# A change to a kernel

A Trainium2 kernel in Tile. Each change is traced through the code before it is run; then its result is given, and at the end why.

## The inputs

From the reference program:

~~~python
D_MODEL = 1024
BATCH = 1
SEQ = 256
DEPTH = 2
N_MIXERS = 2
N_RET_LAYERS = (DEPTH + N_MIXERS - 1) // N_MIXERS
N_SB_LAYERS = DEPTH // N_MIXERS
PLE_DIM = 256
D_FF = 2816
FFN_RES_WEIGHT = 0.5
RET_HEADS = 4
RET_DK = D_MODEL // RET_HEADS
RET_QK = RET_HEADS * RET_DK
RET_DV = 2 * RET_DK
RET_V = RET_HEADS * RET_DV
RET_IN = 2 * RET_QK + 2 * RET_V
RET_CHUNK = 128
ROPE_BASE = 10000.0
GN_EPS = 1e-5
SB_HEADS = 8
SB_DH = D_MODEL // SB_HEADS
SB_WIDTH = SB_HEADS * SB_DH
SB_IN = 3 * SB_WIDTH
SB_BLOCK = 128
N_NORMS = 8
RMS_EPS = 1e-6
CONV_WIDTH = D_MODEL
CONV_K = 3
N_HEADS = 16
HEAD_DIM = D_MODEL // N_HEADS
ATTN_WIDTH = N_HEADS * HEAD_DIM
MOBA_BLOCK = 256
MOBA_TOPK = 3
Q_CHUNK = 64
N_CONV_LAYERS = (DEPTH + 1) // 2
N_ATTN_LAYERS = DEPTH // 2
EPS = 1e-6
NEG = -1e30
_drawn_inputs = setup_inputs
def setup_inputs(seed=0):
    out = dict(first_inputs(seed))
    for name, value in second_inputs(seed + 1).items():
        if name != "x":
            out[name + "_2"] = value
    return out
def setup_inputs(seed=0):
    import zlib
    import numpy as np
    out = dict(_drawn_inputs(seed))
    spreads = {}
    factors = {'norm_g_2': 5.584, 'q_norm_g_2': 8.0, 'k_norm_g_2': 8.0}
    for name, (base, spread) in spreads.items():
        noise = np.random.default_rng([zlib.crc32(name.encode()), seed]).standard_normal(out[name].shape)
        drawn = base * np.exp(spread * noise) if base else spread * noise
        out[name] = __import__('jax').numpy.asarray(drawn.astype(out[name].dtype))
    for name, factor in factors.items():
        out[name] = (out[name] * factor).astype(out[name].dtype)
    return out
~~~

## The kernel

This version passes the check below. Parts that the changes do not touch are left out, as marked.

~~~python
from contextlib import ExitStack
import numpy as np
import concourse.bass as bass
import concourse.tile as tile
from concourse import mybir
from concourse._compat import with_exitstack
F32 = mybir.dt.float32
F32R = mybir.dt.float32r
BF16 = mybir.dt.bfloat16
AF = mybir.ActivationFunctionType
ALU = mybir.AluOpType
AX = mybir.AxisListType
PSUM = bass.MemoryType.PSUM
P = 128
S = 256
D = 1024
KB = D // P
FF = 2816
FC = 256
NCH = FF // FC
# ... lines 21 to 42 left out
class Weights:
# ... lines 44 to 46 left out
        self.raw = []
# ... lines 48 to 58 left out
            raw = self.raw_pool.tile([P, PIECE], F32, name=f"raw{j}", tag="raw", bufs=N_RAW)
# ... lines 60 to 65 left out
        raw = self.raw[j // 2][:, (j % 2) * HALF:(j % 2) * HALF + HALF]
        hi = self.hi_pool.tile([P, HALF], F32R, name=f"hi{j}", tag="hi", bufs=N_HALF)
# ... lines 68 to 96 left out
    def free(self, half):
        self.lag.append((self.clock, half.idx))
    def take(self, n):
        self.taken += 2 * n
        return self.half[self.taken - 2 * n:self.taken]
@with_exitstack
def tile_kernel(ctx, tc, A, stop=99):
# ... lines 104 to 107 left out
    wp_raw = ctx.enter_context(tc.tile_pool(name="wraw", bufs=N_RAW))
    wp_hi = ctx.enter_context(tc.tile_pool(name="whi", bufs=N_HALF))
    wp_lo = ctx.enter_context(tc.tile_pool(name="wlo", bufs=N_HALF))
    hp = ctx.enter_context(tc.tile_pool(name="hp", bufs=1))
    st = ctx.enter_context(tc.tile_pool(name="stat", bufs=6))
    acc = ctx.enter_context(tc.tile_pool(name="acc", bufs=4, space=PSUM))
    mmp = ctx.enter_context(tc.tile_pool(name="mm", bufs=2, space=PSUM))
    trp = ctx.enter_context(tc.tile_pool(name="tr", bufs=2, space=PSUM))
    def proj(w, c0):
        return [
            [(lambda r: r.rearrange("p (k n) -> p k n", k=4),
              w[kh * 512:(kh + 1) * 512, c0:c0 + 512].rearrange("(k p) n -> p k n", p=P))]
            for kh in range(2)
        ]
    def pair(wa, ca, wb, cb):
        return [
            [(lambda r, s=s: r.rearrange("p (k s n) -> p k s n", k=4, s=2)[:, :, s, :],
              w[kh * 512:(kh + 1) * 512, c:c + 256].rearrange("(k p) n -> p k n", p=P))
             for s, (w, c) in enumerate(((wa, ca), (wb, cb)))]
            for kh in range(2)
        ]
    def rows(w, r0):
        return [[(lambda r: r.rearrange("p (k n) -> p k n", k=2),
                  w[r0:r0 + 256, :].rearrange("(k p) n -> p k n", p=P))]]
    specs = []
    def ffn_specs(i, b):
        wg, wu, wd = A["ffn_w_gate"][i, b], A["ffn_w_up"][i, b], A["ffn_w_down"][i, b]
        gu = lambda c: pair(wg, c * FC, wu, c * FC)
        dn = lambda c: rows(wd, c * FC)
        out = gu(0)
        for c in range(1, NCH):
            out += gu(c) + dn(c - 1)
        return out + dn(NCH - 1)
    def ret_specs():
        w, wo = A["ret_w_in"][0], A["ret_w_out"][0]
# ... lines 143 to 152 stand in the diff
        for c in range(0, 1024, 256):
            out += pair(w, c, w, 1024 + c)
        out += proj(w, 2560)
        out += sum((rows(wo, 256 * r) for r in range(4)), [])
        return out
    def ple_specs(i):
        return rows(A["ple_w_proj"][i], 0) + proj(A["ple_w_gate"][i], 0) + proj(A["ple_w_gate"][i], 512)
    def conv_specs():
        w, wo = A["conv_w_in_2"][0], A["conv_w_out_2"][0]
        out = []
        for hf in range(2):
            for blk in (1, 2, 3, 0):
                out += proj(w, 1024 * blk + 512 * hf)
        return out + sum((rows(wo, 256 * r) for r in range(4)), [])
    def moba_specs():
        w, wo = A["attn_w_in_2"][0], A["attn_w_out_2"][0]
        out = proj(w, 3072) + proj(w, 3584) + proj(w, 2048)
        for c in range(0, 1024, 256):
            out += pair(w, c, w, 1024 + c)
        out += proj(w, 2560)
        return out + sum((rows(wo, 256 * r) for r in range(4)), [])
# ... lines 174 to 185 left out
    W = Weights(tc, wp_raw, wp_hi, wp_lo, specs)
# ... lines 187 to 253 left out
    def row_gain(i, n):
        gB = hp.tile([P, D], F32, name=f"gB{i}_{n}", tag="gB")
# ... lines 256 to 261 left out
    def mean_square(src, scale=1.0 / 32.0, name="ms"):
# ... lines 263 to 266 left out
    X = [None, None]
    R = [None, None]
    def prep(t, row):
        xh = hp.tile([P, KB, P], F32R, name=f"xh{t}", tag=f"xh{t}")
        xl = hp.tile([P, KB, P], F32R, name=f"xl{t}", tag=f"xl{t}")
        tr = [trp.tile([P, 4, P], F32, name="trx", tag="tr") for _ in range(2)]
        for kb in range(KB):
            nc.tensor.transpose(tr[kb % 2][:, kb // 2, :], h[t][:, kb * P:(kb + 1) * P], ident)
        split_gain([(xh[:, kb, :], xl[:, kb, :], tr[kb % 2][:, kb // 2, :], GT[:, kb, row:row + 1])
                    for kb in range(KB)])
        ms = mean_square(h[t])
        e = st.tile([P, 1], F32, name="mse", tag="mse")
        nc.gpsimd.tensor_scalar(e, ms, RMS_EPS, None, ALU.add)
        X[t] = (xh, xl)
        R[t] = power(e, name="rstd")
    def split_gain(blocks):
        for hi, lo, src, g in blocks:
            nc.scalar.activation(hi, src, AF.Copy, scale=g)
            nc.vector.scalar_tensor_tensor(lo, src, g, hi.bitcast(F32), ALU.mult, ALU.subtract)
    def mm3(ps, xh, xl, wh, wl, first, last):
        nc.tensor.matmul(ps, xh, wh, start=first, stop=False)
        nc.tensor.matmul(ps, xh, wl, start=False, stop=False)
        nc.tensor.matmul(ps, xl, wh, start=False, stop=last)
    def unit(t, hs, ps=None, kbs=range(KB), hooks=()):
        if ps is None:
            ps = mmp.tile([P, 512], F32, name="mm", tag="mm")
        xh, xl = X[t]
        for kb in kbs:
            p = hs[kb // 2]
            c = slice((kb % 2) * 512, (kb % 2) * 512 + 512)
            mm3(ps, xh[:, kb, :], xl[:, kb, :], p.hi[:, c], p.lo[:, c], kb == 0, kb == KB - 1)
            if t == 1 and kb % 2:
                W.free(p)
            W.tick(3)
            for at, f in hooks:
                if at == kb:
                    f()
        return ps
    def split_copy(dst_h, dst_l, src):
        nc.scalar.activation(dst_h, src, AF.Copy)
# ... lines 307 to 313 stand in the diff
                for k in range(2):
                    yh, yl = lhs(k)
# ... lines 316 to 321 stand in the diff
            return
        for k in range(2):
            yh, yl = lhs(k)
            for hf in range(2):
                nc.tensor.matmul(ac[hf], yh, hs[k].hi[:, cols[hf]], start=first and k == 0, stop=False)
                nc.tensor.matmul(ac[hf], yh, hs[k].lo[:, cols[hf]], start=False, stop=False)
            W.tick(4)
            for hf in range(2):
                nc.tensor.matmul(ac[hf], yl, hs[k].hi[:, cols[hf]], start=False, stop=False)
            if free:
                W.free(hs[k])
            W.tick(2)
    def add_normed(t, src, gB, weight):
        ms, sg = [], []
        for hf in range(2):
            ms.append(mean_square(src[hf], scale=1.0 / (32.0 * weight), name=f"pms{hf}"))
            s = hp.tile([P, 512], F32, name="post", tag="post", bufs=2)
            nc.vector.tensor_tensor(s, src[hf], gB[:, hf * 512:hf * 512 + 512], ALU.mult)
            sg.append(s)
        e = st.tile([P, 1], F32, name="pmse", tag="pmse")
        nc.gpsimd.tensor_scalar(e, ms[0], ms[1], RMS_EPS / weight ** 2, ALU.add, ALU.add)
        r = power(e, name="prstd")
        for hf in range(2):
            c = slice(hf * 512, hf * 512 + 512)
            nc.vector.scalar_tensor_tensor(h[t][:, c], sg[hf], r, h[t][:, c], ALU.mult, ALU.add)
    def ffn(i, b, gB, nxt, emb=None):
        row = i * 8 + 4 * b
        with tc.tile_pool(name="ffn", bufs=2) as fp:
            gup, dnp, hid, hT, mms = {}, {}, {}, {}, {}
            accs = [new_acc(), new_acc()]
            if emb is not None:
                ple_load(emb, fp)
            def GU(c, t, kbs=range(KB), hooks=()):
                if c not in gup:
                    gup[c] = W.take(2)
                ps = mms[t] = unit(t, gup[c], None if kbs[0] == 0 else mms[t], kbs, hooks)
                if kbs[-1] != KB - 1:
                    return
                sg = fp.tile([P, FC], F32, name="sg", tag="sg")
                nc.scalar.activation(sg, ps[:, 0:FC], AF.Silu, scale=R[t])
                hd = fp.tile([P, FC], F32, name="hid", tag="hid", bufs=4)
                nc.vector.scalar_tensor_tensor(hd, ps[:, FC:2 * FC], R[t], sg, ALU.mult, ALU.mult)
                hid[c, t] = hd
                idle()
            def T(c, ts):
                n = len(ts)
                tr = trp.tile([P, 2 * n, P], F32, name="trh", tag="tr")
                for m, t in enumerate(ts):
                    for k in range(2):
                        nc.tensor.transpose(tr[:, 2 * m + k, :], hid[c, t][:, k * P:(k + 1) * P], ident)
                hh = fp.tile([P, 4, P], F32R, name="hh", tag="hh", bufs=2)
                hl = fp.tile([P, 4, P], F32R, name="hl", tag="hl", bufs=2)
# ... lines 374 to 385 stand in the diff
            for c in range(1, L):
                if c == 6 and emb is not None:
                    ple_prep()
                GU(c, 0)
# ... lines 390 to 409 stand in the diff
    def retention(gB, nxt):
        row = 2
        with tc.tile_pool(name="ret", bufs=1) as rp:
# ... lines 413 to 418 left out
            accs = [new_acc(), new_acc()]
            cr, sr = [None, None], [None, None]
            rot, qk = {}, {}
            V, G, Y, YT = {}, {}, {}, {}
            def rope_scale(t):
                cr[t] = rp.tile([P, P], F32, name=f"cr{t}")
                sr[t] = rp.tile([P, P], F32, name=f"sr{t}")
                nc.vector.tensor_scalar(cr[t], cosT[:, t, :], R[t], None, ALU.mult)
                nc.vector.tensor_scalar(sr[t], sinT[:, t, :], R[t], None, ALU.mult)
            def QK(hd, t, pieces, hooks=()):
                ps = unit(t, pieces, hooks=hooks)
                if hd == 0:
                    rope_scale(t)
                pv = ps.rearrange("p (s n) -> p s n", s=4)
                a = rp.tile([P, 2, 2, P], F32, name="ra", tag="ra", bufs=2)
                b = rp.tile([P, 2, 2, P], F32, name="rb", tag="rb")
                cb = cr[t].rearrange("p (o n) -> p o n", o=1).broadcast_to([P, 4, P])
                sb = sr[t].rearrange("p (o n) -> p o n", o=1).broadcast_to([P, 4, P])
                nc.vector.tensor_tensor(a.rearrange("p x s n -> p (x s) n"), pv, cb, ALU.mult)
                nc.vector.tensor_tensor(b.rearrange("p x s n -> p (x s) n"), pv, sb, ALU.mult)
                nc.vector.tensor_tensor(a[:, :, 0, :], a[:, :, 0, :], b[:, :, 1, :], ALU.subtract)
                nc.vector.tensor_tensor(a[:, :, 1, :], a[:, :, 1, :], b[:, :, 0, :], ALU.add)
                rot[t] = a
            def QKT(hd, t):
                if t == 0:
                    qk[hd] = (rp.tile([P, 4, S], F32R, name="qkh", tag="qkh"),
                              rp.tile([P, 4, S], F32R, name="qkl", tag="qkl"))
                tr = trp.tile([P, 4, P], F32, name="trq", tag="tr")
                for k in range(4):
                    nc.tensor.transpose(tr[:, k, :], rot[t][:, k // 2, k % 2, :], ident)
                c = slice(t * P, t * P + P)
                split_copy(qk[hd][0][:, :, c], qk[hd][1][:, :, c], tr)
            def VU(hd, t, pieces):
                ps = unit(t, pieces)
                vh = rp.tile([P, 512], F32R, name=f"vh{t}", tag=f"vh{t}")
                vl = rp.tile([P, 512], F32R, name=f"vl{t}", tag=f"vl{t}")
# ... lines 455 to 462 stand in the diff
            def SC(hd):
                ps = mmp.tile([P, 384], F32, name="sT", tag="mm")
                qh, ql = qk[hd]
                for j, (o, i) in enumerate(((slice(0, 256), slice(0, 256)), (slice(256, 384), slice(128, 256)))):
                    js = slice(j * P, j * P + P)
                    for kb in range(2):
                        mm3(ps[:, o], qh[:, 2 + kb, js], ql[:, 2 + kb, js], qh[:, kb, i], ql[:, kb, i],
                            kb == 0, kb == 1)
                a = rp.tile([P, 384], F32, name="pa", tag="pa")
                ph = rp.tile([P, 384], F32R, name="ph", tag="ph")
                pl = rp.tile([P, 384], F32R, name="pl", tag="pl")
                nc.vector.tensor_tensor(a, ps, decs[hd], ALU.mult)
                nc.scalar.activation(ph, a, AF.Copy)
                nc.vector.tensor_tensor(pl, a, ph.bitcast(F32), ALU.subtract)
                return ph, pl
            def OO(hd, t, pp):
                ps = mmp.tile([P, 512], F32, name="oR", tag="mm")
                ph, pl = pp
                terms = [(0, 0)] if t == 0 else [(128, 0), (256, 1)]
                for n, (c, j) in enumerate(terms):
                    mm3(ps, ph[:, c:c + P], pl[:, c:c + P], V[j][0], V[j][1], n == 0, n == len(terms) - 1)
                bs = st.tile([P, 6], F32, name="bs", tag="bs")
                mv = st.tile([P, 2], F32, name="mv", tag="mv")
                nc.vector.bn_stats(bs, ps)
                nc.vector.bn_aggr(mv, bs)
                e = st.tile([P, 1], F32, name="gne", tag="gne")
                nc.gpsimd.tensor_scalar(e, mv[:, 1:2], GN_EPS, None, ALU.add)
                r = power(e, name="gnr")
                y = rp.tile([P, 512], F32, name="y", tag="y", bufs=2)
                nc.vector.scalar_tensor_tensor(y, ps, mv[:, 0:1], G[t], ALU.subtract, ALU.mult)
                nc.scalar.activation(y, y, AF.Copy, scale=r)
                Y[t] = y
            def YTr(hd, t):
                tr = [trp.tile([P, 2, P], F32, name="try", tag="tr") for _ in range(2)]
                for k in range(4):
                    nc.tensor.transpose(tr[k % 2][:, k // 2, :], Y[t][:, k * P:(k + 1) * P], ident)
                yh = rp.tile([P, 4, P], F32R, name=f"yh{t}", tag=f"yh{t}")
                yl = rp.tile([P, 4, P], F32R, name=f"yl{t}", tag=f"yl{t}")
                gain = lambda kk: GT[:, kk % 8, 21 + kk // 8:22 + kk // 8]
# ... lines 502 to 545 stand in the diff
        with tc.tile_pool(name="ple", bufs=1) as pp:
            wpp = W.take(1)
            accs = [new_acc(), new_acc()]
            def E(t):
                hh, hl = pT[t]
                out_mm(accs[t], lambda k: (hh[:, k, :], hl[:, k, :]), wpp, True, True, t == 1)
            p0, p1 = W.take(2), W.take(2)
            gm = [pp.tile([P, D], F32, name=f"gm{t}") for t in range(2)]
            def G(t, hf, p, hooks=()):
                ps = unit(t, p, hooks=hooks)
                sg = pp.tile([P, 512], F32, name="sig", tag="sig", bufs=2)
                nc.scalar.activation(sg, ps, AF.Sigmoid, scale=R[t])
                nc.vector.tensor_tensor(gm[t][:, hf * 512:hf * 512 + 512], sg, accs[t][hf], ALU.mult)
            E(0)
            G(0, 0, p0, [(5, lambda: prep(1, row))])
            E(1)
# ... lines 562 to 569 stand in the diff
            pn = fp.tile([P, S], F32, name="pn", tag="pn")
            nc.gpsimd.dma_start(pn, A["p"][i, 0, t * P:(t + 1) * P, :])
            pns[t] = pn
# ... lines 573 to 582 left out
    def stick(gB, nxt):
        row = 10
        with tc.tile_pool(name="sb", bufs=1) as sp:
            msk = sp.tile([P, 384], F32, name="msk")
            nc.gpsimd.dma_start(msk, A["sbmask"])
            V = [None, None]
            qk, nat = {}, {}
            Y = [(sp.tile([P, 4, S], F32R, name="yh"), sp.tile([P, 4, S], F32R, name="yl"))]
            scale = 128.0 ** -0.5
            def VU(t, p, hooks=()):
                ps = unit(t, p, hooks=hooks)
                vh = sp.tile([P, 512], F32R, name=f"vh{t}", tag=f"vh{t}", bufs=1)
                vl = sp.tile([P, 512], F32R, name=f"vl{t}", tag=f"vl{t}", bufs=1)
                nc.scalar.activation(vh, ps, AF.Copy, scale=R[t])
                nc.vector.scalar_tensor_tensor(vl, ps, R[t], vh.bitcast(F32), ALU.mult, ALU.subtract)
                V[t] = (vh, vl)
            def QK(t, p, hooks=()):
                ps = unit(t, p, hooks=hooks)
                n = sp.tile([P, 512], F32, name="qkn", tag="qkn", bufs=2)
                nc.vector.tensor_scalar(n[:, 0:256], ps[:, 0:256], R[t], scale, ALU.mult, ALU.mult)
                nc.scalar.activation(n[:, 256:512], ps[:, 256:512], AF.Copy, scale=R[t])
                nat[t] = n
            def QKT(t):
                if t == 0:
                    qk[0] = (sp.tile([P, 4, S], F32R, name="qkh", tag="qkh"),
                             sp.tile([P, 4, S], F32R, name="qkl", tag="qkl"))
                tr = trp.tile([P, 4, P], F32, name="trq", tag="tr")
                for k in range(4):
                    nc.tensor.transpose(tr[:, k, :], nat[t][:, k * P:(k + 1) * P], ident)
                c = slice(t * P, t * P + P)
                split_copy(qk[0][0][:, :, c], qk[0][1][:, :, c], tr)
            def Z(k):
                qh, ql = qk[0]
                ps = acc.tile([P, 384], F32, name="zT", tag="acc")
                for j, (o, i) in enumerate(((slice(0, 256), slice(0, 256)), (slice(256, 384), slice(128, 256)))):
                    js = slice(j * P, j * P + P)
                    mm3(ps[:, o], qh[:, 2 + k, js], ql[:, 2 + k, js], qh[:, k, i], ql[:, k, i], True, True)
                zm = sp.tile([P, 384], F32, name="zm", tag="zm", bufs=2)
                nc.vector.tensor_tensor(zm, ps, msk, ALU.add)
                ab = sp.tile([P, 384], F32, name="ab", tag="ab", bufs=2)
                nc.scalar.activation(ab, zm, AF.Abs)
                nc.scalar.activation(ab, ab, AF.Exp, scale=-1.0)
                nc.scalar.activation(ab, ab, AF.Ln, bias=1.0)
                nc.vector.scalar_tensor_tensor(ab, zm, 0.0, ab, ALU.max, ALU.add)
                sh = sp.tile([P, 384], F32R, name="sh", tag="sh", bufs=4)
                sl = sp.tile([P, 384], F32R, name="sl", tag="sl", bufs=4)
                nc.scalar.activation(sh, ab, AF.Copy)
                nc.vector.tensor_tensor(sl, ab, sh.bitcast(F32), ALU.subtract)
                return zm, sh, sl
            def RC(zz):
                zm, sh, sl = zz
                ps = acc.tile([P, 384], F32, name="rT", tag="acc")
                nc.tensor.matmul(ps, tri[:, 0, :], sh, start=True, stop=False)
                nc.tensor.matmul(ps, tri[:, 0, :], sl, start=False, stop=False)
                nc.tensor.matmul(ps[:, 128:256], tri[:, 1, :], sh[:, 256:384], start=False, stop=False)
                nc.tensor.matmul(ps[:, 128:256], tri[:, 1, :], sl[:, 256:384], start=False, stop=True)
                a = zm
                nc.vector.tensor_tensor(a, zm, ps, ALU.subtract)
                nc.scalar.activation(a, a, AF.Exp)
                ah = sp.tile([P, 384], F32R, name="ah", tag="sh", bufs=4)
                al = sp.tile([P, 384], F32R, name="al", tag="sl", bufs=4)
                nc.scalar.activation(ah, a, AF.Copy)
                nc.vector.tensor_tensor(al, a, ah.bitcast(F32), ALU.subtract)
                return ah, al
            def OT(hd, aa):
                ah, al = aa
                ps = acc.tile([P, S], F32, name="oT", tag="acc")
                c = slice((hd % 4) * P, (hd % 4) * P + P)
                for j, (o, i) in enumerate(((slice(0, 256), slice(0, 256)), (slice(128, 256), slice(256, 384)))):
                    vh, vl = V[j]
                    nc.tensor.matmul(ps[:, o], vh[:, c], ah[:, i], start=j == 0, stop=False)
                    nc.tensor.matmul(ps[:, o], vh[:, c], al[:, i], start=False, stop=False)
                    nc.tensor.matmul(ps[:, o], vl[:, c], ah[:, i], start=False, stop=j == 1)
                split_copy(Y[hd // 4][0][:, hd % 4, :], Y[hd // 4][1][:, hd % 4, :], ps)
            live = {}
            def qkt(f=None):
                QKT(0)
# ... lines 660 to 666 stand in the diff
            def ot(pair):
                for n, q in enumerate(live.pop(pair)):
                    OT(2 * pair + n, q)
            def do(*steps):
                return lambda: [f(*a) for f, *a in steps]
            p = W.take(2)
            VU(0, p, [(5, lambda: prep(1, row))])
            VU(1, p)
            p = W.take(2)
# ... lines 676 to 694 stand in the diff
            Y = [(cv.tile([P, 4, S], F32R, name="yh"), cv.tile([P, 4, S], F32R, name="yl"))]
            un, bn, cs, zs = {}, {}, {}, {}
            for hf in range(2):
                uT = cv.tile([P, 4, S + 2], F32, name="uT", tag="uT", bufs=2)
                nc.gpsimd.memset(uT[:, :, 0:2], 0.0)
                for n, blk in enumerate("cxzb"):
                    p = W.take(2)
                    for t in range(2):
                        first = hf == 0 and n == 0 and t == 0
                        ps = unit(t, p, hooks=[(5, lambda: prep(1, row))] if first else ())
                        if blk == "c":
                            cs[t] = cv.tile([P, 512], F32, name=f"cs{t}", tag=f"cs{t}")
                            nc.scalar.activation(cs[t], ps, AF.Copy, scale=R[t])
                        elif blk == "x":
                            un[t] = cv.tile([P, 512], F32, name=f"un{t}", tag=f"un{t}")
                            nc.vector.scalar_tensor_tensor(un[t], ps, R[t], cs[t], ALU.mult, ALU.mult)
                        elif blk == "z":
                            zs[t] = cv.tile([P, 512], F32, name=f"zs{t}", tag=f"zs{t}")
                            nc.scalar.activation(zs[t], ps, AF.Silu, scale=R[t])
# ... lines 714 to 717 left out
                        else:
                            bn[t] = cv.tile([P, 512], F32, name=f"bn{t}", tag=f"bn{t}")
                            nc.vector.scalar_tensor_tensor(bn[t], ps, R[t], zs[t], ALU.mult, ALU.mult)
                if hf:
                    Y.append(tuple(hp.tile([P, 4, S], F32R, name=f"y{n}", tag=f"x{n}1") for n in "hl"))
                cT = cv.tile([P, 4, S], F32, name="cT", tag="cT")
                for k in range(4):
                    kb = 4 * hf + k
                    nc.vector.tensor_scalar(cT[:, k, :], uT[:, k, 0:S], GT[:, kb, 18:19], None, ALU.mult)
                    for j in (1, 2):
                        nc.vector.scalar_tensor_tensor(
                            cT[:, k, :], uT[:, k, j:S + j], GT[:, kb, 18 + j:19 + j], cT[:, k, :],
                            ALU.mult, ALU.add)
                for t in range(2):
# ... lines 732 to 735 left out
                    c = slice(t * P, t * P + P)
                    nc.vector.tensor_tensor(yc, cT[:, :, c], tr, ALU.mult)
                    yh, yl = (y[:, :, c] for y in Y[hf])
                    nc.scalar.activation(yh, yc, AF.Copy)
                    nc.vector.tensor_tensor(yl, yc, yh.bitcast(F32), ALU.subtract)
            project_out(Y, nxt)
    def project_out(Y, nxt, gB=None, hooks={}):
        accs = [new_acc(), new_acc()]
        n = 0
        hs = W.take(4)
        order = [(0, 0), (1, 0), (0, 1), (1, 1)]
        for t, q in order:
            c = slice(t * P, t * P + P)
# ... lines 749 to 761 stand in the diff
                for hf in range(2):
                    cc = slice(hf * 512, hf * 512 + 512)
                    nc.vector.tensor_tensor(h[t][:, cc], h[t][:, cc], accs[t][hf], ALU.add)
                    if nxt is None:
                        nc.sync.dma_start(out[0, t * P:(t + 1) * P, cc], h[t][:, cc])
    def moba():
        row = 17
        with tc.tile_pool(name="mb", bufs=1) as mp:
            nd = mp.tile([P, 384], F32, name="nd")
            nc.gpsimd.dma_start(nd, A["ndist"])
            Y = [(mp.tile([P, 4, S], F32R, name="yh"), mp.tile([P, 4, S], F32R, name="yl"))]
            sz = [mp.tile([P, D], F32, name=f"sz{t}") for t in range(2)]
            V = [None, None]
            qk, nat = {}, {}
            def ZU(t, hf, p, hooks=()):
                ps = unit(t, p, hooks=hooks)
                nc.scalar.activation(sz[t][:, hf * 512:hf * 512 + 512], ps, AF.Silu, scale=R[t])
            def VU(t, p, hooks=()):
                ps = unit(t, p, hooks=hooks)
                vh = mp.tile([P, 512], F32R, name=f"vh{t}", tag=f"vh{t}")
                vl = mp.tile([P, 512], F32R, name=f"vl{t}", tag=f"vl{t}")
                nc.scalar.activation(vh, ps, AF.Copy, scale=R[t])
                nc.vector.scalar_tensor_tensor(vl, ps, R[t], vh.bitcast(F32), ALU.mult, ALU.subtract)
                V[t] = (vh, vl)
            def QK(t, p, hooks=()):
                ps = unit(t, p, hooks=hooks)
                n = mp.tile([P, 8, 64], F32, name="qkn", tag="qkn", bufs=3)
                nc.scalar.activation(n, ps.rearrange("p (h d) -> p h d", h=8), AF.Copy, scale=R[t])
                sq = mp.tile([P, 8, 64], F32, name="sq", tag="qkn", bufs=3)
                nc.scalar.activation(sq, n, AF.Square, scale=0.125)
                m = st.tile([P, 8], F32, name="hms", tag="hms")
                nc.vector.tensor_reduce(m, sq, AX.X, ALU.add)
                nc.gpsimd.tensor_scalar(m, m, RMS_EPS, None, ALU.add)
                f = power(m, n=8, name="hr")
                nc.vector.tensor_tensor(
                    n, n, f.rearrange("p (h o) -> p h o", o=1).broadcast_to([P, 8, 64]), ALU.mult)
                nat[t] = n.rearrange("p h d -> p (h d)")
            def QKT(t):
                if t == 0:
                    qk[0] = (mp.tile([P, 4, S], F32R, name="qkh", tag="qkh"),
                             mp.tile([P, 4, S], F32R, name="qkl", tag="qkl"))
                tr = [trp.tile([P, 2, P], F32, name="trq", tag="tr") for _ in range(2)]
                for k in (0, 2, 1, 3):
                    nc.tensor.transpose(tr[k // 2][:, k % 2, :], nat[t][:, k * P:(k + 1) * P], ident)
                c = slice(t * P, t * P + P)
                split_gain([(qk[0][0][:, 2 * s:2 * s + 2, c], qk[0][1][:, 2 * s:2 * s + 2, c], tr[s], qkg[:, s:s + 1])
                            for s in range(2)])
            def SC(hd):
                k = hd % 4
                r = slice(64 * (k % 2), 64 * (k % 2) + 64)
                qh, ql = qk[0][0][r, k // 2, :], qk[0][1][r, k // 2, :]
                kh, kl = qk[0][0][r, 2 + k // 2, :], qk[0][1][r, 2 + k // 2, :]
                ps = acc.tile([P, 384], F32, name="sN", tag="acc")
                for i, (o, j) in enumerate(((slice(0, 128), slice(0, 128)), (slice(128, 384), slice(0, 256)))):
# ... lines 816 to 833 stand in the diff
                    nc.tensor.transpose(tr[:, k * P:(k + 1) * P], e[:, k * P:(k + 1) * P], ident)
                ph = mp.tile([P, 384], F32R, name="ph", tag="ph", bufs=4)
                pl = mp.tile([P, 384], F32R, name="pl", tag="pl", bufs=4)
                split_copy(ph, pl, tr)
                return ph, pl
            def PV(hd, pp, o):
                ph, pl = pp
                c = slice((hd % 8) * 64, (hd % 8) * 64 + 64)
                for t, terms in enumerate(([(0, 0)], [(128, 0), (256, 1)])):
                    for n, (b, j) in enumerate(terms):
# ... lines 844 to 846 left out
            rs, o = [], []
            es, pts = {}, {}
            def qkt():
                QKT(0)
                QKT(1)
            def sc(*hds):
                for hd in hds:
                    es[hd] = SC(hd)
            def pt(*hds):
                for hd in hds:
                    pts[hd] = PT(es.pop(hd))
            def pv(*hds):
# ... lines 859 to 864 stand in the diff
                        on, o[g][t].rearrange("p (h d) -> p h d", h=8),
                        rs[g][:, t, :].rearrange("p (h o) -> p h o", o=1).broadcast_to([P, 8, 64]), ALU.mult)
                    of = on.rearrange("p h d -> p (h d)")
                    nc.vector.tensor_tensor(of, of, sz[t][:, g * 512:g * 512 + 512], ALU.mult)
                    ys[t] = of
            def heads_T(g):
                for t in range(2):
# ... lines 872 to 874 left out
                    c = slice(t * P, t * P + P)
                    split_copy(Y[g][0][:, :, c], Y[g][1][:, :, c], tr)
            def new_o():
                o.append(new_acc())
                rs.append(mp.tile([P, 2, 8], F32, name="rs", tag="rs", bufs=2))
            ys = {}
            do = lambda *steps: lambda: [f(*a) for f, *a in steps]
            for hf in range(2):
                p = W.take(2)
                ZU(0, hf, p, [(5, lambda: prep(1, row))] if hf == 0 else ())
                ZU(1, hf, p)
            p = W.take(2)
            VU(0, p)
            VU(1, p)
            p = W.take(2)
            QK(0, p)
            QK(1, p)
# ... lines 892 to 907 stand in the diff
                0: do((pv, 8, 9, 10, 11), (pt, 12, 13)),
                1: do((pt, 14, 15), (pv, 12, 13), (pv, 14, 15), (heads_out, 1)),
                3: do((heads_T, 1)),
            }
            project_out(Y, None, None, hooks)
# ... lines 913 to 925 left out
    prep(0, 0)
    for n, f in enumerate(phases[:stop]):
# ... lines 928 to 933 left out
def shape_constants():
    f = np.float32
    j = np.arange(P)[:, None]
    i = np.arange(P)[None, :]
    decay = np.zeros((4, P, 384), f)
    for hd in range(4):
        lg = np.log1p(-(2.0 ** (-5.0 - hd)))
        for c, (jt, it) in enumerate(((0, 0), (0, 1), (1, 1))):
            d = (i + P * it) - (j + P * jt)
            decay[hd, :, c * P:(c + 1) * P] = np.where(d >= 0, np.exp(np.maximum(d, 0) * lg), 0.0) / 16.0
    sbmask = np.zeros((P, 384), f)
    for c in (0, 2):
        sbmask[:, c * P:(c + 1) * P] = np.where(j < i, 0.0, -1e30)
# ... lines 947 to 953 stand in the diff
        "ident": np.eye(P, dtype=f),
        "decay": decay,
        "sbmask": sbmask,
        "ndist": ndist,
        "tri": tri,
        "inv": np.ascontiguousarray(np.broadcast_to(inv[None, :], (P, P))),
# ... lines 960 to 966 left out
def build(arrays, stop=99):
    import concourse.bacc as _bacc
    nc = _bacc.Bacc("TRN2", target_bir_lowering=False, num_devices=1)
    A = {}
    for name, a in arrays.items():
        A[name[3:-5]] = nc.dram_tensor(name, a.shape, mybir.dt.from_np(a.dtype), kind="ExternalInput").ap()
    A["out"] = nc.dram_tensor("out_0_dram", (1, S, D), F32, kind="ExternalOutput").ap()
# ... lines 974 to 984 left out
~~~

## The check

Each version is built for the chip and then run in the instruction-level simulator with its race detector on. The run must end, and the outputs must be finite and agree with the reference within bounds. A version can fail by a data race, a semaphore race, a deadlock, NaN or inf, wrong values, a read of memory that it has not written, or a refusal by the build. The simulator fills memory that was never written with NaN and refuses most reads of bytes that still belong to an earlier tile. Tile gives a tile its slot at its first write; tiles of one tag take their slots in the order in which the code first writes them, while other ready work may be reordered; a deadlock over slots is found when the kernel is built.

## Change 1, to the kernel above

~~~diff
--- before.py
+++ after.py
@@ -143,10 +143,10 @@
         out = []
         for h in range(4):
             out += pair(w, 256 * h, w, 1024 + 256 * h)
-            if h:
+            if 0 < h < 3:
                 out += rows(wo, 512 * (h - 1)) + rows(wo, 512 * (h - 1) + 256)
-            out += proj(w, 2048 + 512 * h) + proj(w, 4096 + 512 * h)
-        return out + rows(wo, 1536) + rows(wo, 1792)
+            out += proj(w, 4096 + 512 * h) + proj(w, 2048 + 512 * h)
+        return out + sum((rows(wo, r) for r in range(1024, 2048, 256)), [])
     def sb_specs():
         w, wo = A["sb_w_in"][0], A["sb_w_out"][0]
         out = proj(w, 2048)
@@ -307,7 +307,7 @@
         nc.vector.tensor_tensor(dst_l, src, dst_h.bitcast(F32), ALU.subtract)
     def new_acc():
         return [acc.tile([P, 512], F32, name=f"acc{hf}", tag="acc") for hf in range(2)]
-    def out_mm(ac, lhs, hs, first, last, free):
+    def out_mm(ac, lhs, hs, first, last, free, mid=None):
         cols = [slice(0, 512), slice(512, 1024)]
         if last:
             for hf in range(2):
@@ -316,6 +316,8 @@
                     mm3(ac[hf], yh, yl, hs[k].hi[:, cols[hf]], hs[k].lo[:, cols[hf]],
                         first and k == 0, k == 1)
                     W.tick(3)
+                if hf == 0 and mid:
+                    mid()
             if free:
                 W.free(hs[0])
                 W.free(hs[1])
@@ -374,12 +376,12 @@
                 split_copy(hh[:, 0:2 * n, :], hl[:, 0:2 * n, :], tr)
                 for m, t in enumerate(ts):
                     hT[c, t] = (hh[:, 2 * m:2 * m + 2, :], hl[:, 2 * m:2 * m + 2, :])
-            def DN(c, t):
+            def DN(c, t, mid=None):
                 if c not in dnp:
                     dnp[c] = W.take(1)
                 hh, hl = hT[c, t]
                 out_mm(accs[t], lambda k: (hh[:, k, :], hl[:, k, :]), dnp[c],
-                       c == 0, c == NCH - 1, t == 1)
+                       c == 0, c == NCH - 1, t == 1, mid)
             L = NCH - 1
             GU(0, 0, hooks=[(5, lambda: prep(1, row))])
             GU(0, 1)
@@ -390,20 +392,20 @@
                 T(c - 1, (0, 1))
                 GU(c, 1)
                 DN(c - 1, 0)
-                DN(c - 1, 1)
+                if c < L - 1:
+                    DN(c - 1, 1)
             GU(L, 0)
             T(L - 1, (0, 1))
-            GU(L, 1, range(0, 2))
+            DN(L - 2, 1)
             DN(L - 1, 0)
             T(L, (0,))
-            GU(L, 1, range(2, 4))
+            GU(L, 1, range(0, 2))
             DN(L, 0)
             add_normed(0, accs[0], gB, 0.5)
-            GU(L, 1, range(4, 8))
+            GU(L, 1, range(2, 8))
             DN(L - 1, 1)
             T(L, (1,))
-            prep(0, nxt)
-            DN(L, 1)
+            DN(L, 1, lambda: prep(0, nxt))
             add_normed(1, accs[1], gB, 0.5)
     def finish_mixer(t, ac, gB):
         add_normed(t, ac, gB, 1.0)
@@ -455,8 +457,8 @@
                 nc.scalar.activation(vh, ps, AF.Copy, scale=R[t])
                 nc.vector.scalar_tensor_tensor(vl, ps, R[t], vh.bitcast(F32), ALU.mult, ALU.subtract)
                 V[t] = (vh, vl)
-            def GUn(hd, t, pieces):
-                ps = unit(t, pieces)
+            def GUn(hd, t, pieces, hooks=()):
+                ps = unit(t, pieces, hooks=hooks)
                 g = rp.tile([P, 512], F32, name=f"g{t}", tag=f"g{t}")
                 nc.scalar.activation(g, ps, AF.Silu, scale=R[t])
                 G[t] = g
@@ -502,44 +504,51 @@
                 split_gain([(yh[:, k, :], yl[:, k, :], tr[k % 2][:, k // 2, :], gain(4 * hd + k))
                             for k in range(4)])
                 YT[t] = (yh, yl)
-            def OUT(hd, t, hs):
+            def OUT(hd, t, hs, qs=(0, 1), mid=None):
                 yh, yl = YT[t]
-                for q in range(2):
+                for q in qs:
                     out_mm(accs[t], lambda k: (yh[:, 2 * q + k, :], yl[:, 2 * q + k, :]), hs[2 * q:2 * q + 2],
-                           hd == 0 and q == 0, hd == 3 and q == 1, t == 1)
+                           hd == 0 and q == 0, hd == 3 and q == 1, t == 1, mid)
+            def step(f, *a):
+                return lambda: f(*a)
+            def sc(hd):
+                pp[hd] = SC(hd)
+            pp = {}
             for hd in range(4):
                 if hd < 3:
                     load_decay(hd + 1)
                 p = W.take(2)
-                QK(hd, 0, p, [(5, lambda: prep(1, row))] if hd == 0 else ())
-                if hd:
-                    YTr(hd - 1, 0)
-                QK(hd, 1, p)
-                QKT(hd, 0)
-                if hd:
-                    po = W.take(2)
-                    OUT(hd - 1, 0, po)
-                    YTr(hd - 1, 1)
-                    QKT(hd, 1)
+                if hd == 0:
+                    QK(hd, 0, p, [(5, step(prep, 1, row))])
+                    QK(hd, 1, p)
+                else:
+                    QK(hd, 0, p, [(2, step(OO, hd - 1, 0, pp[hd - 1]))])
+                    QK(hd, 1, p, [(2, step(OO, hd - 1, 1, pp[hd - 1])), (6, step(YTr, hd - 1, 0))])
+                    if hd < 3:
+                        po = W.take(2)
+                        OUT(hd - 1, 0, po)
+                p = W.take(2)
+                GUn(hd, 0, p, [(1, step(QKT, hd, 0)), (5, step(QKT, hd, 1))] +
+                    ([(3, step(YTr, hd - 1, 1))] if hd else []))
+                if 0 < hd < 3:
                     OUT(hd - 1, 1, po)
+                GUn(hd, 1, p, [(3, step(sc, hd))])
                 p = W.take(2)
                 VU(hd, 0, p)
-                if not hd:
-                    QKT(hd, 1)
                 VU(hd, 1, p)
-                p = W.take(2)
-                GUn(hd, 0, p)
-                pp = SC(hd)
-                GUn(hd, 1, p)
-                OO(hd, 0, pp)
-                OO(hd, 1, pp)
             po = W.take(2)
+            OUT(2, 0, po, (0,))
+            OO(3, 0, pp[3])
+            OO(3, 1, pp[3])
+            OUT(2, 0, po, (1,))
+            OUT(2, 1, po, (0,))
             YTr(3, 0)
+            OUT(2, 1, po, (1,))
+            YTr(3, 1)
+            po = W.take(2)
             OUT(3, 0, po)
             finish_mixer(0, accs[0], gB)
-            YTr(3, 1)
-            OUT(3, 1, po)
-            prep(0, nxt)
+            OUT(3, 1, po, mid=step(prep, 0, nxt))
             finish_mixer(1, accs[1], gB)
     def ple(i, gB, nxt):
         row = i * 8 + 6
@@ -562,8 +571,7 @@
             G(0, 1, p1)
             add_normed(0, [gm[0][:, 0:512], gm[0][:, 512:1024]], gB, 1.0)
             G(1, 0, p0)
-            G(1, 1, p1)
-            prep(0, nxt)
+            G(1, 1, p1, [(5, lambda: prep(0, nxt))])
             add_normed(1, [gm[1][:, 0:512], gm[1][:, 512:1024]], gB, 1.0)
     def ple_load(i, fp):
         for t in range(2):
@@ -660,7 +668,9 @@
                 QKT(1)
             def z(pair):
                 if pair == 0:
-                    nc.scalar.preload_act_table_set("natural_log_exp_and_others")
+                    pre = nc.scalar.preload_act_table_set("natural_log_exp_and_others")
+                    tc.keep_in_program_order(pre)
+                    tc.issue_after(pre)
                 live[pair] = [Z(0), Z(1)]
             def rc(pair):
                 live[pair] = [RC(q) for q in live[pair]]
@@ -676,19 +686,19 @@
             QK(0, p)
             QK(1, p)
             p = W.take(2)
-            QK(0, p, [(3, qkt), (7, do((z, 0)))])
-            QK(1, p, [(7, do((rc, 0)))])
-            p = W.take(2)
-            QK(0, p, [(3, qkt), (7, do((ot, 0), (z, 1)))])
-            QK(1, p, [(7, do((rc, 1)))])
-            p = W.take(2)
-            QK(0, p, [(3, qkt), (7, do((ot, 1), (z, 2)))])
-            QK(1, p, [(7, do((rc, 2)))])
-            p = W.take(2)
-            VU(0, p, [(3, qkt), (7, do((z, 3)))])
-            VU(1, p, [(7, do((rc, 3)))])
+            QK(0, p, [(3, qkt), (6, do((z, 0)))])
+            QK(1, p)
+            p = W.take(2)
+            QK(0, p, [(1, do((rc, 0))), (3, qkt), (6, do((ot, 0), (z, 1)))])
+            QK(1, p)
+            p = W.take(2)
+            QK(0, p, [(1, do((rc, 1))), (3, qkt), (6, do((ot, 1), (z, 2)))])
+            QK(1, p)
+            p = W.take(2)
+            VU(0, p, [(1, do((rc, 2))), (3, qkt), (6, do((z, 3)))])
+            VU(1, p)
             Y.append(tuple(hp.tile([P, 4, S], F32R, name=f"y{n}", tag=f"x{n}1") for n in "hl"))
-            project_out(Y, nxt, gB, {0: do((ot, 2)), 1: do((ot, 3))})
+            project_out(Y, nxt, gB, {0: do((rc, 3)), 1: do((ot, 2)), 2: do((ot, 3))})
     def conv(nxt):
         row = 16
         with tc.tile_pool(name="cv", bufs=1) as cv:
@@ -749,13 +759,12 @@
             for r in range(2):
                 out_mm(accs[t], lambda k: tuple(y[:, 2 * r + k, c] for y in Y[q]),
                        hs[4 * q + 2 * r:4 * q + 2 * r + 2],
-                       q == 0 and r == 0, q == 1 and r == 1, t == 1)
+                       q == 0 and r == 0, q == 1 and r == 1, t == 1,
+                       (lambda: prep(0, nxt)) if t == 1 and nxt is not None else None)
                 if n in hooks:
                     hooks[n]()
                 n += 1
             if q == 1:
-                if t == 1 and nxt is not None:
-                    prep(0, nxt)
                 if gB is not None:
                     add_normed(t, accs[t], gB, 1.0)
                     continue
@@ -816,18 +825,14 @@
                     c = slice(i * P, i * P + P)
                     mm3(ps[:, o], qh[:, c], ql[:, c], kh[:, j], kl[:, j], True, True)
                 s = mp.tile([P, 384], F32, name="s", tag="s", bufs=4)
-                nc.vector.scalar_tensor_tensor(s, nd, float(2.0 ** (-8.0 * (hd + 1) / 16)), ps, ALU.mult, ALU.add)
+                nc.vector.scalar_tensor_tensor(s, nd, float(2.0 ** (-8.0 * (hd + 1) / 16)), ps, ALU.mult, ALU.subtract)
                 m = st.tile([P, 2], F32, name="smx", tag="smx")
-                nc.vector.tensor_reduce(m[:, 0:1], s[:, 0:128], AX.X, ALU.max)
-                nc.vector.tensor_reduce(m[:, 1:2], s[:, 128:384], AX.X, ALU.max)
-                nm = st.tile([P, 2], F32, name="nmx", tag="nmx")
-                nc.gpsimd.tensor_scalar(nm, m, -1.0, None, ALU.mult)
-                e = s
-                sm = st.tile([P, 2], F32, name="ssm", tag="ssm")
-                nc.scalar.activation(e[:, 0:128], s[:, 0:128], AF.Exp, bias=nm[:, 0:1], accum_out=sm[:, 0:1])
-                nc.scalar.activation(e[:, 128:384], s[:, 128:384], AF.Exp, bias=nm[:, 1:2], accum_out=sm[:, 1:2])
-                nc.vector.reciprocal(rs[hd // 8][:, :, hd % 8], sm)
-                return e
+                nc.vector.tensor_reduce(m[:, 0:1], s[:, 0:128], AX.X, ALU.min)
+                nc.vector.tensor_reduce(m[:, 1:2], s[:, 128:384], AX.X, ALU.min)
+                for i, c in enumerate((slice(0, 128), slice(128, 384))):
+                    nc.scalar.activation(s[:, c], s[:, c], AF.Exp, bias=m[:, i:i + 1], scale=-1.0,
+                                         accum_out=rs[hd // 8][:, i, hd % 8:hd % 8 + 1])
+                return s
             def PT(e):
                 tr = trp.tile([P, 384], F32, name="trP", tag="tr")
                 for k in range(3):
@@ -859,6 +864,7 @@
                 for hd in hds:
                     PV(hd, pts.pop(hd), o[hd // 8])
             def heads_out(g):
+                nc.vector.reciprocal(rs[g], rs[g])
                 for t in range(2):
                     on = mp.tile([P, 8, 64], F32, name="on", tag="qkn", bufs=3)
                     nc.vector.tensor_tensor(
@@ -892,16 +898,16 @@
             new_o()
             p = W.take(2)
             QK(0, p, [(6, qkt)])
-            QK(1, p, [(1, do((sc, 0, 1))), (4, do((sc, 2, 3))), (6, do((pt, 0, 1)))])
-            p = W.take(2)
-            QK(0, p, [(1, do((pt, 2, 3), (pv, 0, 1))), (3, do((pv, 2, 3))), (6, qkt)])
-            QK(1, p, [(1, do((sc, 4, 5))), (4, do((sc, 6, 7))), (6, do((pt, 4, 5)))])
-            p = W.take(2)
-            QK(0, p, [(1, do((pt, 6, 7), (pv, 4, 5))), (3, do((pv, 6, 7))), (5, do((heads_out, 0))), (6, qkt)])
+            QK(1, p, [(1, do((sc, 0, 1))), (3, do((sc, 2, 3))), (7, do((pt, 0, 1)))])
+            p = W.take(2)
+            QK(0, p, [(1, do((pt, 2, 3))), (3, do((pv, 0, 1))), (5, do((pv, 2, 3))), (6, qkt)])
+            QK(1, p, [(1, do((sc, 4, 5))), (3, do((sc, 6, 7))), (7, do((pt, 4, 5)))])
+            p = W.take(2)
+            QK(0, p, [(1, do((pt, 6, 7))), (3, do((pv, 4, 5))), (5, do((pv, 6, 7), (heads_out, 0))), (6, qkt)])
             new_o()
-            QK(1, p, [(1, do((sc, 8, 9))), (3, do((heads_T, 0))), (4, do((sc, 10, 11))), (6, do((pt, 8, 9)))])
-            p = W.take(2)
-            VU(0, p, [(1, do((pt, 10, 11))), (6, qkt)])
+            QK(1, p, [(1, do((sc, 8, 9))), (3, do((sc, 10, 11))), (5, do((heads_T, 0))), (7, do((pt, 8, 9)))])
+            p = W.take(2)
+            VU(0, p, [(2, do((pt, 10, 11))), (6, qkt)])
             VU(1, p, [(1, do((sc, 12, 13))), (4, do((sc, 14, 15)))])
             Y.append(tuple(hp.tile([P, 4, S], F32R, name=f"y{n}", tag=f"x{n}1") for n in "hl"))
             hooks = {
@@ -947,7 +953,7 @@
     ndist = np.zeros((P, 384), f)
     for c, (qt, kt) in enumerate(((0, 0), (1, 0), (1, 1))):
         d = (j + P * qt) - (i + P * kt)
-        ndist[:, c * P:(c + 1) * P] = np.where(d >= 0, -d, -1e33)
+        ndist[:, c * P:(c + 1) * P] = np.where(d >= 0, d, 1e33)
     tri = np.stack([(j >= i), np.ones((P, P), bool)]).astype(f)
     inv = np.power(f(10000.0), -(np.arange(P, dtype=f) / f(P))).astype(f)
     return {
~~~

### Trace

1. The hunks in order.
- `ret_specs`: `wo` rows of head 2 move to the end; gate columns come before value columns.
- `out_mm`, `DN`, `OUT`, `GUn`: new `mid` and `hooks` arguments.
- `ffn`: `DN(L-2, 1)` moves later; `prep(0, nxt)` becomes `mid`. Tags `hh`, `hl` (2), `mm` (2).
- `retention`: new order; tags `g`, `vh`, `yh`, `qkh`, `ph` (1 each), `y`, `ra` (2).
- `ple`: `prep(0, nxt)` becomes a hook at kb 5.
- `z`: two new `tc` calls on `pre`.
- `stick`: hooks move; tags `acc` (4), `zm` (2), `sh`, `sl` (4), `xh1`, `xl1`.
- `project_out`: `prep` becomes `mid`.
- `moba`: negated scores, min, `accum_out` into `rs`, reciprocal in `heads_out`, hooks moved.
- `ndist`: sign flipped.

2. Do specs and takes agree in retention? Head 0: specs pair, gate, value; takes QK, GUn, VU. Heads 1 and 2: pair, two `rows`, gate, value; takes QK, `po`, GUn, VU. Head 3 has no `rows` and no `po`. The tail has four `rows` from 1024, taken as two `W.take(2)`: 1024 to 1535 for head 2, 1536 to 2047 for head 3. They agree. At head 1, `po` frees at `OUT(0,1)`, after `GUn(1,0)` has read all four gate halves: eight halves live. `N_HALF` is left out.

3. Retention reads. `OO(hd-1, t)` runs in the next head's QK units and reads `G[t]`, `V`, `pp[hd-1]`, before `GUn(hd)`, `VU(hd)` and `sc(hd)` replace them. `YTr(hd-1,1)` at kb 3 of `GUn(hd,0)` precedes `OUT(hd-1,1)`. For head 3, `YTr(2,0)` and `YTr(2,1)` run in the loop. In the tail, `YTr(3,0)` follows both `OUT(2,0)` calls and `YTr(3,1)` both `OUT(2,1)` calls, so one slot per tag is enough. Tag `mm`: an open unit plus one hook tile makes two, and the earlier unit's readers need nothing later. `ra`: both rotations are read by QKT before the next head writes.

4. `ffn`, L = 10. Trips 1 to 8 run both DN; trip 9 runs only `DN(8,0)`. Then `T(9)` takes the second `hh` slot while `hT[8]` holds the first. `DN(8,1)` and `DN(9,0)` follow, so `T(10,(0,))` finds the slot of `hT[8]` released. `T(10,(1,))` follows `DN(9,1)`. Take order: gu9, dn8, gu10, dn9, dn10, as in `ffn_specs`. Accumulation order per `accs[t]` stays 8, 9, 10.

5. `prep(0, nxt)` as `mid` fires only under `if last:` and `hf == 0`. It reads `h[0]`, which `add_normed(0, ...)` or the `h` add has already written in each caller. It replaces `X[0]`, `R[0]` while only t = 1 work remains. In `ple`, the unit `G(1,1)` reads `X[1]`, `R[1]`. Nothing stale is read.

6. `stick`, tag `acc`, four slots, first writes in code order. z0 takes two, rc0 two. Then ot0 (2), z1 (2), rc1 (2), ot1, z2, rc2, z3. Each PSUM tile is read straight after its matmuls. `zm` (2): z1 follows rc0, z2 follows rc1, z3 follows rc2, so both slots are released in time. `sh` (4): z0 two, rc0 two, z1 two after rc0 released, ot0 releases before rc1. In the last stage z2's `sh` are read by rc2, rc2's `ah` hold two slots, z3's `sh` take the other two. All four are live on entry to `project_out`.

7. `project_out` in `stick`, hooks `{0: rc 3, 1: ot 2, 2: ot 3}`. n = 0: `out_mm(accs[0], ...)` takes two `acc` slots, held until `add_normed(0)`. Hook 0 runs `RC` on the first of pair 3. Its `ps` takes a third `acc` slot, and its four matmuls read the first `sh`, `sl`. Then `ah = sp.tile(..., tag="sh", bufs=4)` needs a slot. The live tiles are `ah` 2a, `ah` 2b, `sh` 3a, `sh` 3b. `sh` 3a was read by those matmuls and is released, so `ah` 3a gets it; `ah` 3b likewise takes `sh` 3b. The fourth `acc` slot serves the second `RC`. No cycle on `sh`.

8. Hook 1, `ot(2)`: `OT(4)` and `OT(5)` take the two `acc` slots released by `RC`. They write `Y[1]` on tags `xh1`, `xl1` of `hp` with one slot; `X[1]` was last read by `VU(1, p)`, already done. They read `V` of the second group, correct for heads 4 and 5.

9. n = 2: `order[1]` is `(1, 0)`, so `out_mm(accs[1], ...)` first writes both tiles of `accs[1]`, taking slots three and four once `OT(4)`, `OT(5)` are copied out. Hook 2 then runs `ot(3)`: `ps = acc.tile([P, S], F32, name="oT", tag="acc")` is a fifth tile. Can any of the four be released? `accs[0]` is released after `add_normed(0, ...)`, which needs the matmuls of `(0, 1)`. At r = 1 these read `y[:, 2 * r + k, c]` of `Y[1]`, rows 2 and 3, which `OT(6)`, from that fifth tile, and `OT(7)` write through `split_copy`. `accs[1]` needs the same rows at `(1, 1)`. In the passing code `ot(3)` is hook 1 and takes its slots before `accs[1]` does. Reordering cannot help, since first writes of one tag keep code order. `OT(6)` waits for a slot, and every slot waits for `OT(6)`: a cycle on every schedule.

10. The `tc` calls in `z`. `tc.issue_after(pre)` stands outside a `with`, so it encloses no instruction. What `preload_act_table_set` returns and what `keep_in_program_order` accepts is not printed; the Trainium skill does not say. A refusal here at tracing is possible and would come before scheduling.

11. `moba` arithmetic. `s = nd*slope - ps` with `nd = d` is the negated old score; masked entries are 1e33 times a slope of at least 2^-8, finite. `Exp(-s + min s)` equals the old `exp(score - max)`, and masked entries give 0. `rs[g][:, i, hd % 8]` is written for all eight heads and both i before `heads_out(g)`: `sc` 0 to 7, and `sc` 8 to 15. `acc`: `o[0]` holds two slots, scores rotate through two; `o[1]` is first written at hook 0 beside `accs[0]`, after `sc(14,15)`, and is released at hook 1 before n = 2. `s` (4): `pt(0..3)` precede `sc(4,5)`; `pt(8..11)` precede `sc(12..15)`. `ph` (4): `pv(0..3)` precede `pt(4,5)`; `pv(8..11)` precede `pt(12,13)`.

12. Weighing. The cycle of step 9 is certain from printed lines: four `acc` slots, two open accumulator pairs, and a fifth tile they depend on. The builder calls of step 10 and the weight slots of step 2 are only possible. The forecast is a deadlock over `acc` slots, found when the kernel is built.

Verdict before the run: it deadlocks (chance of passing: 4 in 100).

### Result

The version deadlocked.

~~~text
DeadlockException: Deadlock detected!
Tile gB1_5_7809 (needed by I-7810, InstDMACopy from kernel.py::256) is waiting for a slot of tag 'gB' of pool 'hp' (bufs=1); all of that tag's slots are held by gB1_3_6710.
Tile oT_7631 (needed by I-7632, InstMatmult from kernel.py::661) is waiting for a slot of tag 'acc' of pool 'acc' (bufs=4); all of that tag's slots are held by acc0_7540, acc0_7542, acc1_7541, acc1_7543.
Tile hi308_7675 (needed by I-7677, InstActivation from kernel.py::70) is waiting for a slot of tag 'hi' of pool 'whi' (bufs=10); all of that tag's slots are held by hi298_7361, hi299_7371, hi300_7388, hi301_7423, hi302_7514, hi303_7524, hi304_7548, hi305_7558, hi306_7653, hi307_7663.
Tile raw157_7691 (needed by I-7692, InstDMACopy from kernel.py::61) is waiting for a slot of tag 'raw' of pool 'wraw' (bufs=3); all of that tag's slots are held by raw154_7528, raw155_7562, raw156_7667.
If the tiles on a line above must be live at the same time, raise bufs= for their tag or give some of them another tag.
  line 988, in kernel: nc = build(arrays)
  line 980, in build: with tile.TileContext(nc) as tc:
~~~

## Trying a fix

Step 9 found it: `oT_7631` is `ot(3)`'s fifth `acc` tile, and the four holders acc0_7540, acc1_7541, acc0_7542, acc1_7543 are both accumulator pairs. Repair: `ot(3)` must take its slots before n = 2; hook 1, behind `ot(2)`, is the latest such place.

~~~diff
--- before.py
+++ after.py
@@ -699,5 +699,5 @@
             VU(1, p)
             Y.append(tuple(hp.tile([P, 4, S], F32R, name=f"y{n}", tag=f"x{n}1") for n in "hl"))
-            project_out(Y, nxt, gB, {0: do((rc, 3)), 1: do((ot, 2)), 2: do((ot, 3))})
+            project_out(Y, nxt, gB, {0: do((rc, 3)), 1: do((ot, 2), (ot, 3))})
     def conv(nxt):
         row = 16
~~~

`OT(6)` and `OT(7)` now reuse the two slots of `OT(4)` and `OT(5)`; `accs[1]` takes them after the copies, so at most four `acc` tiles are live. All of `Y[1]` is written before n = 4 reads it. The `gB`, `hi` and `raw` waits should fall away as followers. `conv`, `moba` and the left-out parts could still hide a second fault, but their printed slot orders close, so a pass is likely. Chance of passing: 86 in 100.

The patched version passed the check.

The run confirms that the patch breaks the cycle, and no second fault appeared; the patched version was not run on a chip. It cures the fault: `ot(3)` takes its slots before `accs[1]` opens. It gives up the place of `ot(3)` behind the n = 2 matmuls, while `rc(3)` stays at hook 0. By the same count of slots, `ot(2)` at hook 0 behind `rc(3)`, with `ot(3)` at hook 1, should break the cycle too, but that version was not run. No run tested the other hunks alone.

## Why change 1 failed

The rule comes from the message and from what the check states of Tile: a tile waits until a slot of its tag is released, and first writes of one tag keep code order. So, while the tag and its `bufs` stay as they are, a tile whose result the holders need before they can be released must be first written before they take the last slot. Before the change `ot 3` ran at hook 1, ahead of the first write of `accs[1]`. The `gB`, `hi` and `raw` waits went with the cycle.

On a chip. The build stops while the instructions are being ordered, so no program exists and nothing reaches a chip.

The trace in hindsight. Step 9 decided the case and holds. Step 10 rested on unprinted builder behaviour; the build reached scheduling and the patched version keeps both `tc` calls, so no refusal arises there. Step 2 left `N_HALF` open; the message gives tag `hi` bufs=10, above the eight halves counted, and the patched version keeps the same retention order.

To carry over. When a change moves the first write of a tile behind the first writes of longer-lived tiles of the same tag, count the slots held at that point in order of first write. If all are held, check whether every holder needs, before it can be released, the new tile's result or work that is held up behind the new tile's first write, as by a fixed order on its engine.
